# A change to a kernel

A Trainium2 kernel in raw Bass. Each change is traced through the code before it is run; then its result is given, and at the end why.

## The inputs

From the reference program:

~~~python
D_MODEL = 1024
BATCH = 1
SEQ = 256
DEPTH = 1
DA_HEADS = 4
DA_HD = 64
DA_WIDTH = DA_HEADS * 2 * DA_HD
ML_HEADS = 4
ML_HD = 128
ML_WIDTH = ML_HEADS * ML_HD
CONV_W = 4
CHUNK = 64
Q_BLOCK = 128
N_GROUPS = 4
EXPERTS_PER_GROUP = 8
TOP_K = 2
D_EXPERT = 256
EPS = 1e-6
IN_SIZES = (DA_WIDTH, DA_WIDTH, DA_WIDTH,
            2 * ML_WIDTH, ML_WIDTH, ML_WIDTH,
            2 * ML_HEADS,
            D_MODEL, D_MODEL)
N_IN = sum(IN_SIZES)
kernel_name = 'hybrid_diffattn_mlstm_hmoe_adaln'
_drawn_inputs = setup_inputs
def setup_inputs(seed: int = 0) -> dict:
    key = jax.random.key(seed)
    ks = jax.random.split(key, 32)
    L, D, G, E, F = DEPTH, D_MODEL, N_GROUPS, EXPERTS_PER_GROUP, D_EXPERT
    nrm = lambda k, shape, s: jax.random.normal(k, shape, jnp.float32) * s
    f_bias = jnp.broadcast_to(jnp.linspace(3.0, 6.0, ML_HEADS, dtype=jnp.float32), (L, ML_HEADS))
    b_if = jnp.concatenate([nrm(ks[5], (L, ML_HEADS), 0.1),
                            f_bias + nrm(ks[6], (L, ML_HEADS), 0.1)], axis=-1)
    return {
        'x': nrm(ks[0], (BATCH, SEQ, D), 1.0),
        'c': nrm(ks[1], (BATCH, D), 1.0),
        'w_ada': nrm(ks[2], (L, D, 6 * D), 0.5 * D ** -0.5),
        'b_ada': nrm(ks[3], (L, 6 * D), 0.01),
        'norm1': 1.0 + nrm(ks[4], (L, D), 0.02),
        'w_in': nrm(ks[7], (L, D, N_IN), D ** -0.5),
        'b_if': b_if,
        'conv_w': nrm(ks[8], (L, CONV_W, 2 * ML_WIDTH), CONV_W ** -0.5),
        'conv_b': nrm(ks[9], (L, 2 * ML_WIDTH), 0.01),
        'lam_q1': nrm(ks[10], (L, DA_HD), 0.1),
        'lam_k1': nrm(ks[11], (L, DA_HD), 0.1),
        'lam_q2': nrm(ks[12], (L, DA_HD), 0.1),
        'lam_k2': nrm(ks[13], (L, DA_HD), 0.1),
        'diff_norm': 1.0 + nrm(ks[14], (L, 2 * DA_HD), 0.02),
        'mlstm_norm': 1.0 + nrm(ks[15], (L, ML_HD), 0.02),
        'w_br_a': nrm(ks[16], (L, DA_WIDTH, D), DA_WIDTH ** -0.5),
        'w_br_m': nrm(ks[17], (L, ML_WIDTH, D), ML_WIDTH ** -0.5),
        'w_out': nrm(ks[18], (L, D, D), D ** -0.5),
        'norm2': 1.0 + nrm(ks[19], (L, D), 0.02),
        'w_rg': nrm(ks[20], (L, D, G), D ** -0.5),
        'b_rg': nrm(ks[21], (L, G), 0.01),
        'w_re': nrm(ks[22], (L, D, G * E), D ** -0.5),
        'b_re': nrm(ks[23], (L, G * E), 0.01),
        'w_e1': nrm(ks[24], (L, G, E, D, F), D ** -0.5),
        'w_e3': nrm(ks[25], (L, G, E, D, F), D ** -0.5),
        'w_e2': nrm(ks[26], (L, G, E, F, D), F ** -0.5),
        'norm_f': 1.0 + nrm(ks[27], (D,), 0.02),
    }
def setup_inputs(seed=0):
    import zlib
    import numpy as np
    out = dict(_drawn_inputs(seed))
    spreads = {}
    factors = {'b_ada': 4.398,
     'norm1': 6.064,
     'conv_b': 64.0,
     'lam_q1': 8.0,
     'lam_q2': 4.417,
     'diff_norm': 8.0,
     'mlstm_norm': 8.0,
     'norm2': 4.487,
     'b_rg': 8.0,
     'b_re': 8.0,
     'norm_f': 9.676}
    for name, (base, spread) in spreads.items():
        noise = np.random.default_rng([zlib.crc32(name.encode()), seed]).standard_normal(out[name].shape)
        drawn = base * np.exp(spread * noise) if base else spread * noise
        out[name] = __import__('jax').numpy.asarray(drawn.astype(out[name].dtype))
    for name, factor in factors.items():
        out[name] = (out[name] * factor).astype(out[name].dtype)
    return out
~~~

## The kernel

This version passes the check below. Parts that the changes do not touch are left out, as marked.

~~~python
from contextlib import ExitStack
import numpy as np
import concourse.bass as bass
from concourse import mybir
F32 = mybir.dt.float32
F32R = mybir.dt.float32r
I32 = mybir.dt.int32
U32 = mybir.dt.uint32
ALU = mybir.AluOpType
ACT = mybir.ActivationFunctionType
AX = mybir.AxisListType
P = 128
D, T = 1024, 256
KD, TT = D // P, T // P
HEADS, DA_HD = 4, 64
EPS = 1e-6
G, E, F = 4, 8, 256
NE = G * E
QUAD = 4
NQ = NE // QUAD
CAP = P // QUAD
# ... lines 22 to 26 left out
SLOTS = RING + HI + 1
UNIT = 2048
PART = 512
FIRST = 1536
ROWS, NROWS = {}, 0
for _name, _n in (("c", 8), ("norm1", 8), ("norm2", 8), ("b_ada", 48), ("conv_w", 32),
                  ("conv_b", 8), ("diff_norm", 1), ("mlstm_norm", 1)):
    ROWS[_name] = (NROWS, NROWS + _n)
# ... lines 35 to 58 stand in the diff
UP_UNITS = 8
QU = len(QUAD_UNITS)
# ... lines 61 to 63 left out
assert LOOP * QU % YSLOTS == 0 and NQ % LOOP == 0
TURNS = LOOP * QU // YSLOTS
# ... lines 66 to 77 stand in the diff
HT, QKT, GM, MQK, LATE, X_HOME, XN_HOME, ATT, OG = range(SLOTS, SLOTS + 9)
MOD_HOME = (RING - 2, RING - 1, GM, MQK, X_HOME, XN_HOME, ATT, QKT)
def place(n):
    kind, k = UNITS[n]
    if kind == "mod":
# ... lines 83 to 97 stand in the diff
                      ("b_r", (G + NE,)), ("w_r", (KD, G + NE)), ("slot", (TT, QUAD, CAP)), ("iota8", (TT, 8))):
    CONSTS[_name] = (NCONST, _shape)
    NCONST += int(np.prod(_shape))
NFRONT = CONSTS["alibi"][0]
def constants(inputs):
    out = np.zeros((P, NCONST), np.float32)
    def put(name, value):
        c0, shape = CONSTS[name]
        out[:, c0:c0 + int(np.prod(shape))] = np.broadcast_to(value, (P,) + shape).reshape(P, -1)
    i = np.arange(P)
    rows = [np.asarray(inputs[name], np.float32).reshape(-1, P) for name in ROWS]
# ... lines 109 to 115 left out
    w_r = np.concatenate([np.asarray(inputs["w_rg"])[0], np.asarray(inputs["w_re"])[0]], axis=1)
# ... lines 117 to 128 left out
def layouts(inputs):
    def rows(w, c0, n):
        k = w.shape[0] // P
        return w[:, c0:c0 + n].reshape(k, P, n).transpose(1, 0, 2).reshape(P, k * n)
    x, w_ada, w_in = inputs["x"][0], inputs["w_ada"][0], inputs["w_in"][0]
    src = {"in": (w_in, 256), "br_a": (inputs["w_br_a"][0], 512), "br_m": (inputs["w_br_m"][0], 512),
           "out": (inputs["w_out"][0], 256)}
# ... lines 136 to 143 stand in the diff
    out = {name: w.transpose(0, 2, 1, 3).reshape(NE, P, UNIT) for name, w in experts.items()}
    out["xT"] = x.T.reshape(KD, P, T).transpose(1, 0, 2).reshape(P, KD * T)
    out["x"] = x.reshape(TT, P, D).transpose(1, 0, 2).reshape(P, TT * D)
    out["mod"] = w_ada[:, 0:2 * D].T.reshape(2, KD, P, D).transpose(1, 2, 0, 3).reshape(KD, P, UNIT)
# ... lines 148 to 154 stand in the diff
    with ExitStack() as ctx:
        def sb(name, shape, dt=F32):
            return ctx.enter_context(nc.sbuf_tensor(name, [P] + list(shape), dt))
        def sem(name):
            return ctx.enter_context(nc.semaphore(name))
# ... lines 160 to 172 left out
        gm, merged_lo = both("gm", [KD, T])
# ... lines 174 to 177 left out
        o_att = sb("o_att", [4096])
# ... lines 179 to 187 left out
        ga = gm
        gm2 = mqk
        sc = att[:].rearrange("p (h c n) -> p h c n", h=HEADS, c=2)
        rest = raw[:].rearrange("p k n -> p (k n)")
# ... lines 192 to 194 left out
        gt1b = att[:, 0:1024]
        gt2b = att[:, 1024:2048]
        nfb = att[:, 2048:3072]
        yT, yT_hi = qkT, raw_r[:, :, 0:T]
        hT_hi = his_r[:, HI, :].rearrange("p (k n) -> p k n", k=KD)
# ... lines 200 to 206 stand in the diff
        pgate = spare[:, 256:512].rearrange("p (t e n) -> p t e n", t=TT, e=QUAD)
# ... lines 208 to 213 left out
        def K(name):
            c0, shape = CONSTS[name]
# ... lines 216 to 221 left out
        ident, ones, cols, w_r, b_r, lamv = K("ident"), K("ones"), K("cols"), K("w_r"), K("b_r"), K("lam")
# ... lines 223 to 225 left out
        def col(name, i=0, n=1):
            r0 = ROWS[name][0]
            return cols[:, r0 + i:r0 + i + n]
        small_at, small = [0], {}
        def S(name, n=1):
            if name not in small:
                small[name] = (small_at[0], n)
                small_at[0] += n
            a, n = small[name]
            return sm[:, a:a + n]
# ... lines 236 to 248 left out
        cs_b = ctx.enter_context(nc.psum_tensor("cs_b", [P, D], F32))
        bank += [cs_b[:, 0:512], cs_b[:, 512:1024]]
        bank_full = [sem(f"bank_full{i}") for i in range(8)]
        bank_free = [sem(f"bank_free{i}") for i in range(8)]
        def pb(job):
            return bank[BANK[job]]
        def full(job):
            return bank_full[BANK[job]], TURN[job] + 1
        def free(job):
            return bank_free[BANK[job]], TURN[job] + 1
        def filled(ins, job):
            ins.then_inc(bank_full[BANK[job]], 1)
        def release(ins, job):
# ... lines 262 to 269 stand in the diff
        names = ["sq", "std", "xn_r", "cs_r", "cols_r", "mod1", "mod_h", "gates", "gexp", "gln", "grows", "conv_out",
                 "mqk_r", "smax", "pexp", "a_r", "emn", "warg", "wexp", "pv", "h_sq", "var2", "std2", "hn_r", "var3", "std3",
                 "mod2", "wr_r", "merged", "lexp", "lam_e", "x2", "sq2", "var4", "std4", "x2n", "lg_r",
# ... lines 273 to 279 stand in the diff
            return place(n) if n < NPRE else ORDER[(n - NPRE) % XSLOTS]
        def landed_value(n):
            return 16 * sum(slot_of(m) == slot_of(n) for m in range(n + 1))
        def landed_total(i):
            return 16 * sum(slot_of(m) == i for m in range(NPRE + NU))
        def slot(i):
            if i < RING:
                return ring[:, i, :]
            if i < SLOTS:
                return his[:, i - RING, :]
            if i == LATE:
                return late[:, 0:UNIT]
            if i == OG:
                return o_att[:, 0:UNIT]
            if i == ATT:
                return att[:, 0:UNIT]
            return {HT: hT, QKT: qkT, GM: gm, MQK: mqk, X_HOME: x, XN_HOME: xn}[i][:].rearrange("p a n -> p (a n)")
        def unit(n, k):
            return slot(slot_of(n)).rearrange("p (k n) -> p k n", k=k)
        def hi(d):
            return his_r[:, d % HI, :]
        def spent(n):
# ... lines 302 to 307 stand in the diff
        def lows(d):
            return sum(w // PART for w in WIDTH[:d + 1])
        block = ctx.enter_context(nc.Block())
        @block.sync
        def _(sp):
            sp.dma_start(const[:, 0:NFRONT], t["const"][:, 0:NFRONT]).then_inc(const_in, 16)
            for i in range(2):
                sp.dma_start(hT[:, 4 * i:4 * i + 4, :].rearrange("p k n -> p (k n)"), t["xT"][:, 1024 * i:1024 * i + 1024]
                             ).then_inc((xT0_in, xT1_in)[i], 16)
            for n, (kind, k) in enumerate(UNITS):
                i = slot_of(n)
                held = [m for m in range(n) if slot_of(m) == i]
                if held:
                    sp.wait_ge(*spent(held[-1]))
                if kind == "block":
                    sp.dma_start(slot(i)[:, 0:FIRST], t["block"][k]).then_inc(landed[i], 16)
                    continue
                sp.dma_start(slot(i), t["mod"][k] if kind == "mod" else t["rest"][n - NFIRST]).then_inc(landed[i], 16)
                if n == NFIRST + 1:
                    sp.dma_start(const[:, NFRONT:NCONST], t["const"][:, NFRONT:NCONST]).then_inc(const2_in, 16)
                if n == NFIRST + 8:
                    sp.wait_ge(s["mod1"], MOD_HOME.index(X_HOME) + 1)
                    sp.dma_start(x[:].rearrange("p a n -> p (a n)"), t["x"]).then_inc(x_in, 16)
            def load(i, q, u):
# ... lines 332 to 334 left out
                sp.dma_start(slot(i), expert).then_inc(landed[i], 16)
# ... lines 336 to 341 stand in the diff
                    sp.wait_ge(s["x2n"], TT)
                    sp.wait_ge(s["y_set"], 1)
                else:
                    sp.wait_ge(*full(job))
                load(slot_of(NPRE + m), m // QU, m % QU)
            for m in range(XSLOTS, NU):
                sp.wait_ge(used, m - XSLOTS + 1)
                load(slot_of(NPRE + m), m // QU, m % QU)
            sp.wait_ge(s["flag_r"], 1)
            over = sp.value_load(flag[0:1, 0:1], min_val=0, max_val=1)
            with sp.If(over > 0):
                sp.wait_ge(used, NU)
                with sp.Fori(1, PASSES) as p:
                    with sp.Fori(0, NQ // LOOP) as r:
                        for m in range(LOOP * QU):
                            sp.wait_ge(used, (p * (NQ // LOOP) + r) * (LOOP * QU) + (m - YSLOTS + 1))
                            load(ORDER[m % YSLOTS], r * LOOP + m // QU, m % QU)
            for tt in range(TT):
                for c in range(2):
                    sl = slice(512 * c, 512 * c + 512)
# ... lines 362 to 365 left out
        def _(pool):
            pool.wait_ge(*full("ss"))
            pool.memset(vaug[:, :, :, P:P + 1], 1.0).then_inc(s["pads"], 1)
            for d, n in enumerate(DENSE):
                pool.wait_ge(s["w_hi"], d + 1)
                for c in range(0, WIDTH[d], PART):
                    sl = slice(c, c + PART)
# ... lines 373 to 375 left out
        def _(act):
            chain = [0]
            def link(ins):
                chain[0] += 1
                ins.then_inc(act_chain, 1)
                act.wait_ge(act_chain, chain[0])
# ... lines 382 to 419 left out
            def tap(i):
# ... lines 421 to 438 left out
            def values(i):
                act.wait_ge(s["pads"], 1)
                act.wait_ge(*full(f"mv{i}"))
                release(act.activation(vaug[:, :, 2 * i:2 * i + 2, 0:P],
                                       pb(f"mv{i}")[:].rearrange("p (t h n) -> p t h n", t=2, h=2), ACT.Copy), f"mv{i}")
# ... lines 444 to 473 left out
            act.wait_ge(*free("cols"))
            act.activation(S("emn", 8), S("ccol", 16)[:, 8:16], ACT.Exp).then_inc(s["emn"], 1)
            for h in range(HEADS):
                if h % 2:
                    act.wait_ge(*free(f"Mb{h // 2}"))
# ... lines 479 to 487 left out
            for i in range(4):
# ... lines 489 to 496 stand in the diff
                    ins = act.activation(o[:, tt, h * P:(h + 1) * P], pb(f"o{tt}")[:, h * P:(h + 1) * P], ACT.Square,
                                         accum_out=S("ms2", 8)[:, tt * 4 + h:tt * 4 + h + 1])
# ... lines 499 to 501 left out
            for i in range(4):
                act.wait_ge(*full(f"ga{i}"))
# ... lines 504 to 506 left out
            for h in range(HEADS):
                act.wait_ge(*free(f"num{h}"))
# ... lines 509 to 518 left out
            for i in range(2):
                act.wait_ge(*full(f"yaT{i}"))
                for dst in (yT, yT_hi):
                    ins = act.activation(dst[:, 2 * i:2 * i + 2, :], pb(f"yaT{i}")[:].rearrange("p (a n) -> p a n", a=2),
                                         ACT.Identity, scale=S("dgain", 1), bias=0.0)
# ... lines 524 to 530 stand in the diff
                release(act.activation(gm2[:, 2 * i:2 * i + 2, :], pb(f"gm{i}")[:].rearrange("p (a n) -> p a n", a=2),
                                       ACT.Sigmoid), f"gm{i}")
                split(23 + i)
            for i in range(2):
                act.wait_ge(*full(f"ymT{i}"))
# ... lines 536 to 541 left out
            for i in range(4):
                act.wait_ge(s["merged"], i + 1)
                act.activation(merged_hi[:, 2 * i:2 * i + 2, :], ga[:, 2 * i:2 * i + 2, :], ACT.Copy).then_inc(s["m_hi"], 1)
# ... lines 545 to 615 left out
        def _(dve):
            chain = [0]
            def link(ins):
                chain[0] += 1
                ins.then_inc(dve_chain, 1)
                dve.wait_ge(dve_chain, chain[0])
# ... lines 622 to 645 stand in the diff
                dve.wait_ge(landed[slot_of(n)], landed_value(n))
                w = slot(slot_of(n))[:, a * D:(a + 1) * D]
# ... lines 648 to 650 left out
            def modulated_low(k):
                dve.wait_ge(s["h_hi"], k + 1)
                dve.wait_ge(s["h_t"], k + 1)
                dve.tensor_tensor(hT_lo[:, k, :], tbuf[:, k % 2, :], hT_hi[:, k, :].bitcast(F32),
                                  ALU.subtract).then_inc(s["h_lo"], 1)
            def normalize(i):
                two = hT[:, 2 * i:2 * i + 2, :]
                dve.tensor_tensor(two, two, r1b.unsqueeze(1).to_broadcast([P, 2, T]), ALU.mult).then_inc(s["xn_r"], 1)
            dve.wait_ge(const_in, 16)
            dve.tensor_scalar(S("dgain", 1), col("diff_norm"), 1.0 - LAMBDA_INIT, None, ALU.mult)
            dve.scalar_tensor_tensor(out=S("nb", KD), in0=col("b_ada", 8, 8), scalar=1.0, in1=col("norm1", 0, 8),
                                     op0=ALU.add, op1=ALU.mult).then_inc(s["cols_r"], 1)
            dve.wait_ge(s["if_hi"], 1)
            dve.tensor_tensor(w_if_r[:, :, 8:16], K("w_if"), w_if_r[:, :, 0:8].bitcast(F32),
                              ALU.subtract).then_inc(s["if_hi"], 1)
            dve.wait_ge(xT1_in, 16)
            dve.tensor_tensor(squares[:, 6:8, :], hT[:, 6:8, :], hT[:, 6:8, :], ALU.mult).then_inc(s["sq_d"], 1)
            dve.wait_ge(*full("ss"))
# ... lines 669 to 672 left out
            dve.wait_ge(*full("cs0"))
            dve.wait_ge(*full("cs1"))
            modulation(0, 0)
            modulation(0, 1)
            for k in range(KD):
# ... lines 678 to 680 left out
                    modulation(k + 1, 0)
# ... lines 682 to 689 stand in the diff
                dve.wait_ge(*full(f"v{tt}"))
                release(dve.tensor_copy(v[:, tt, :], pb(f"v{tt}")[:]), f"v{tt}")
            dve.wait_ge(const2_in, 16)
# ... lines 693 to 696 left out
            B2, A2 = S("B2", KD), S("A2", KD)
            def gate_inputs():
                dve.wait_ge(*full("ifT"))
                release(dve.tensor_copy(grow[0:4, 0:2, :], pb("ifT")[0:4, :].rearrange("p (a n) -> p a n", a=2)), "ifT")
                dve.wait_ge(*free("ifT"))
# ... lines 702 to 723 left out
            def sums(h):
# ... lines 725 to 752 left out
            sums(0)
            sums(1)
# ... lines 755 to 767 stand in the diff
                job = f"Mb{h // 2}"
                dve.wait_ge(*full(job))
# ... lines 770 to 772 left out
                if h % 2:
                    release(ins, job)
                else:
# ... lines 776 to 786 stand in the diff
            link(dve.reciprocal(S("r2", 8), S("std2", 8)))
            for tt in range(TT):
                release(dve.tensor_tensor(o[:, tt, :].rearrange("p (h n) -> p h n", h=4),
# ... lines 790 to 800 stand in the diff
                dve.wait_ge(*full(job))
                release(dve.scalar_tensor_tensor(out=wts[h], in0=pb(job)[:, 0:384], scalar=P ** -0.5,
                                                 in1=wts[h], op0=ALU.mult, op1=ALU.mult), job)
            def hidden(h):
                job = f"num{h}"
                dve.wait_ge(*full(job))
# ... lines 807 to 813 left out
                for tt in range(TT):
                    ins = dve.scalar_tensor_tensor(out=osig[:, tt, h * P:(h + 1) * P], in0=nd[:, tt, 0:P],
# ... lines 816 to 823 stand in the diff
            decay(2)
            hidden(1)
# ... lines 826 to 833 stand in the diff
                view = osig[:, tt, :].rearrange("p (h n) -> p h n", h=4)
                dve.tensor_tensor(view, view, S("r3", 8)[:, 4 * tt:4 * tt + 4].unsqueeze(2).to_broadcast([P, 4, P]),
                                  ALU.mult).then_inc(s["hn_r"], 1)
            def y_low(name, i):
                dve.wait_ge(*free(f"y{name}T{i}"))
# ... lines 839 to 852 stand in the diff
                dve.tensor_tensor(merged_lo[:, two, :], ga[:, two, :], merged_hi[:, two, :].bitcast(F32),
                                  ALU.subtract).then_inc(s["m_lo"], 1)
            for i in range(4):
                job, view, va = f"brm{i}", gm2[:, 2 * i:2 * i + 2, :], ga[:, 2 * i:2 * i + 2, :]
                dve.wait_ge(*free(f"gm{i}"))
                dve.wait_ge(*full(job))
                release(dve.tensor_tensor(view, pb(job)[:].rearrange("p (a n) -> p a n", a=2), view, ALU.mult), job)
                dve.wait_ge(*free(job))
# ... lines 861 to 864 left out
            def residual(i):
                if i == 0:
                    dve.wait_ge(x_in, 16)
                dve.wait_ge(*full(f"wo{i}"))
# ... lines 869 to 872 left out
                release(dve.tensor_tensor(tv, pb(f"wo{i}")[:].rearrange("p (t n) -> p t n", t=2), g, ALU.mult), f"wo{i}")
# ... lines 874 to 880 stand in the diff
            dve.memset(outs2, 0.0).then_inc(s["o_dve"], 1)
# ... lines 882 to 884 left out
            dve.tensor_scalar(S("var4", TT), S("ms4s", TT), 1.0 / D, EPS, ALU.mult, ALU.add).then_inc(s["var4"], 1)
            dve.wait_ge(s["std4"], 1)
            own(dve.reciprocal(S("r4", TT), S("std4", TT)), "r4", 1)
            lg, g8 = R("lg", TT, 36), R("g8", TT, 8)
            link(dve.memset(g8, -3.0e38))
            dve.wait_ge(*full("lg"))
            release(dve.tensor_tensor(lg, pb("lg")[:, 0:72].rearrange("p (t n) -> p t n", t=2),
                                      S("r4", TT).unsqueeze(2).to_broadcast([P, TT, 36]), ALU.mult), "lg")
            dve.wait_ge(*free("lg"))
# ... lines 894 to 929 left out
            NX = NE + QUAD
            gate, rank = R("gate", TT, NX), R("rank", TT, NX)
            dve.wait_ge(*full("rank"))
            link(dve.scalar_tensor_tensor(out=rank[:, :, 0:NE], in0=pb("rank")[:, 0:2 * NE].rearrange("p (t n) -> p t n", t=2),
                                          scalar=1.0, in1=mask, op0=ALU.add, op1=ALU.mult))
            link(dve.tensor_scalar(rank[:, :, 0:NE], rank[:, :, 0:NE], -1.0, None, ALU.add))
# ... lines 936 to 942 stand in the diff
            link(dve.tensor_scalar(den, R("e2", TT), 1.0, None, ALU.add))
# ... lines 944 to 964 left out
                dve.tensor_tensor(pone[:], K("slot"), rank[:, :, at].unsqueeze(3).to_broadcast([P, TT, QUAD, CAP]),
                                  ALU.is_equal).then_inc(s["moe_chain"], 1)
# ... lines 967 to 969 left out
            def quad(q, it, b):
# ... lines 971 to 981 left out
                for c in range(2):
                    sl = slice(512 * c, 512 * c + 512)
# ... lines 984 to 1001 left out
            dve.wait_ge(nf_in, 16)
            for tt in range(TT):
# ... lines 1004 to 1007 left out
                dve.scalar_tensor_tensor(out=v5, in0=S("ms5", 4)[:, 2 * tt + 1:2 * tt + 2], scalar=1.0 / D, in1=m5,
                                         op0=ALU.mult, op1=ALU.add).then_inc(s["var5"], 1)
                dve.wait_ge(s["std5"], tt + 1)
                link(dve.reciprocal(r5, S("std5", TT)[:, tt:tt + 1]))
                for c in range(2):
                    sl = slice(512 * c, 512 * c + 512)
                    dve.scalar_tensor_tensor(out=x[:, tt, sl], in0=y_banks[2 * tt + c][:], scalar=r5, in1=nfb[:, sl],
# ... lines 1015 to 1061 stand in the diff
            def product(out, a, b, nk):
# ... lines 1063 to 1117 left out
            for k in range(KD):
# ... lines 1119 to 1123 left out
                pe.wait_ge(s["h_lo"], k + 1)
                first_pass(k, w_hi, hT_lo[:, k, :], False, False)
                pe.wait_ge(s["w_lo"], lows(k))
# ... lines 1127 to 1133 stand in the diff
                pe.matmul(ps[0:16, 0:T], w_if_r[:, k, :], hT_hi[:, k, :], start=(k == 0), stop=False, skip_group_check=True)
            for k in range(KD):
# ... lines 1136 to 1145 left out
            for h in range(HEADS):
                proj_T(f"ml{h}", hsrc, next_dense(8))
                if h == 0:
                    for i in range(4):
                        pe.wait_ge(*free(f"qk{i}"))
                scores(h)
            ps = take("ifT")
            pe.wait_ge(*free("if"))
            for g in range(2):
                ins = pe.matmul(ps[0:4, g * T:(g + 1) * T], K("stack")[0:16, 4 * g:4 * g + 4], grow[0:16, 2, :],
                                start=True, stop=True)
# ... lines 1157 to 1165 stand in the diff
                for j in range(3):
# ... lines 1167 to 1172 left out
            pe.wait_ge(const2_in, 16)
# ... lines 1174 to 1178 left out
            for i in range(2):
                ps = take(f"Mb{i}")
                for j in range(2):
# ... lines 1182 to 1188 stand in the diff
            def times_v(h):
                pe.wait_ge(*free(f"aT{h}"))
# ... lines 1191 to 1205 left out
            transpose_a(2)
            transpose_a(3)
# ... lines 1208 to 1215 stand in the diff
            for k in range(KD):
# ... lines 1217 to 1224 left out
            def numerator(h):
                ps = take(f"num{h}")
                pe.wait_ge(*free(f"ms{h}"))
                pe.wait_ge(*free("mv0"))
                pe.wait_ge(*free("mv1"))
                n = P + 1
                pe.matmul(ps[:, 0:n], wts[h][:, 0:P], vaug[:, 0, h, :], start=True, stop=True)
# ... lines 1232 to 1239 stand in the diff
            numerator(0)
# ... lines 1241 to 1246 left out
            for i in range(2):
                ps = take(f"yaT{i}")
                pe.wait_ge(*free("o0"))
                pe.wait_ge(*free("o1"))
# ... lines 1251 to 1266 left out
            for name, y0 in (("a", 0), ("m", 4)):
# ... lines 1268 to 1270 left out
                for u in range(2):
# ... lines 1272 to 1278 stand in the diff
                proj(f"wo{i}", merged_src, next_dense(8))
# ... lines 1280 to 1290 left out
            turn_x(0)
# ... lines 1292 to 1298 stand in the diff
                    for tt in range(TT):
# ... lines 1300 to 1302 left out
            for i in range(3):
                pe.wait_ge(*free(f"x2T{i}"))
                logits((2 * i, 2 * i + 1))
            turn_x(3)
            pe.wait_ge(*free("x2T3"))
            filled(logits((6, 7)), "lg")
            for job in ("x2T1", "wo3", "x2T2", "x2T3"):
                pe.wait_ge(*free(job))
            for tt in range(TT):
                for c in range(2):
# ... lines 1313 to 1320 stand in the diff
            tri = K("tri")
# ... lines 1322 to 1359 left out
            def up(w, r, j, b):
                half = slice(0, F) if w == "w1" else slice(F, 2 * F)
# ... lines 1362 to 1368 left out
            def down(r, j):
                wt = [arrived("w2", e, r, j) for e in range(QUAD)]
                for c in range(2):
                    for f in range(2):
                        for e in range(QUAD):
                            ins = pe.matmul(out_banks[c][e * CAP:(e + 1) * CAP, :], hidT[:, f, e * CAP:(e + 1) * CAP],
                                            wt[e][:, f, 512 * c:512 * c + 512], start=(f == 0), stop=(f == 1),
                                            tile_position=(0, e * CAP))
# ... lines 1377 to 1430 left out
~~~

## The check

Each version is built for the chip and then run in the instruction-level simulator with its race detector on. The run must end, and the outputs must be finite and agree with the reference within bounds. A version can fail by a data race, a semaphore race, a deadlock, NaN or inf, wrong values, a read of memory that it has not written, or a refusal by the build. The simulator fills memory that was never written with NaN and refuses most reads of bytes that still belong to an earlier tile.

## Change 1, to the kernel above

~~~diff
--- before.py
+++ after.py
@@ -35,24 +35,27 @@
     NROWS += _n
 C_Q, C_K, C_V, C_MQK, C_MV, C_MO, C_IF, C_GA, C_GM = 0, 512, 1024, 1536, 2560, 3072, 3584, 3592, 4616
 def unit_list():
-    def ada(i):
-        return [("ada", (i, k)) for k in range(0, KD, 2)]
+    def ada(*parts):
+        return [("ada", part) for part in parts]
     def w_in(c0, n):
         return [("in", c0 + 256 * i) for i in range(n)]
     units = [u for k in range(KD) for u in (("mod", k), ("block", k))]
-    units += w_in(C_MQK, 4) + w_in(C_MV, 2) + ada(3) + w_in(C_MO, 1) + ada(4) + w_in(C_MO + 256, 1)
-    units += w_in(C_GA, 1) + ada(2) + w_in(C_GA + 256, 3) + w_in(C_GM, 4)
-    units += [("br_a", 0), ("br_a", 512), ("br_m", 0), ("br_m", 512)] + ada(5)
+    units += w_in(C_MQK, 4) + w_in(C_MV, 2) + ada((3, 0)) + w_in(C_MO, 1) + ada((3, 1), (3, 2)) + w_in(C_MO + 256, 1)
+    units += ada((3, 3)) + w_in(C_GA, 1) + ada((4, 0), (4, 1)) + w_in(C_GA + 256, 1) + ada((4, 2), (4, 3))
+    for i, c0 in enumerate((C_GA + 512, C_GA + 768, C_GM, C_GM + 256, C_GM + 512, C_GM + 768)):
+        units += w_in(c0, 1) + ada((2, i) if i < 4 else (5, i - 4))
+    units += [("br_a", 0)] + ada((5, 2)) + [("br_a", 512)] + ada((5, 3)) + [("br_m", 0), ("br_m", 512)]
     units += [("out", 256 * i) for i in range(4)]
     return units
 def unit_jobs():
-    jobs = [name for k in range(KD) for name in (f"mod{k}", f"k{k}")]
-    jobs += ["ml0", "ml1", "ml2", "ml3", "mv0", "mv1"] + ["ada3"] * 4 + ["mo0"] + ["ada4"] * 4 + ["mo1", "ga0"] + ["ada2"] * 4
-    jobs += [f"ga{i}" for i in range(1, 4)] + [f"gm{i}" for i in range(4)]
-    return jobs + ["bra1", "bra3", "brm1", "brm3"] + ["ada5"] * 4 + [f"wo{i}" for i in range(4)]
+    jobs = [f"ml{i}" for i in range(4)] + ["mv0", "mv1", "mo0", "mo1"] + [f"ga{i}" for i in range(4)]
+    jobs += [f"gm{i}" for i in range(4)] + ["bra1", "bra3", "brm1", "brm3"] + [f"wo{i}" for i in range(4)]
+    jobs = iter(jobs)
+    return [None if kind in ("mod", "block", "ada") else next(jobs) for kind, _ in UNITS]
 UNITS = unit_list()
 NPRE = len(UNITS)
 NFIRST = 2 * KD
+ADA = [n for n, (kind, _) in enumerate(UNITS) if kind == "ada"]
 DENSE = [n for n, (kind, _) in enumerate(UNITS) if kind not in ("ada", "mod")]
 WIDTH = [FIRST if UNITS[n][0] == "block" else UNIT for n in DENSE]
 QUAD_UNITS = [(w, e) for w in ("w1", "w3", "w2") for e in range(QUAD)]
@@ -66,12 +69,13 @@
 NU = NQ * QU
 QUAD_POS = {u: i for i, u in enumerate(QUAD_UNITS)}
 FIRST_JOBS = ([("ss", 0), ("cs0", 6), ("cs1", 7)] + [(f"qk{i}", i) for i in range(4)] + [("v0", 4), ("v1", 5)])
-JOBS = (["if", "ml0", "s0", "s1", "ml1", "s2", "s3", "ml2", "s4", "s5", "ml3", "s6", "s7", "ifT", "mv0", "mv1", "ada3", "mo0",
-         "adaT3", "aT0", "aT1", "cols", "Mb0", "Mb1", "ada4", "mo1", "o0", "o1", "aT2", "aT3", "ga0", "adaT4", "ada2", "ga1",
-         "rb", "gt1b0", "gt1b1", "ms0", "ms1", "ga2", "num0", "ms2", "num1", "ms3", "ga3", "num2", "num3"]
+JOBS = (["if", "ml0", "s0", "s1", "ml1", "s2", "s3", "ml2", "s4", "s5", "ml3", "s6", "s7", "ifT", "mv0", "mv1", "mo0",
+         "aT0", "aT1", "cols", "Mb0", "Mb1", "mo1", "o0", "o1", "aT2", "aT3", "ga0", "ga1",
+         "rb", "ms0", "ms1", "ga2", "num0", "ms2", "num1", "ms3", "ga3", "num2", "num3"]
         + ["yaT0", "yaT1"] + [f"gm{i}" for i in range(4)] + ["ymT0", "ymT1"]
-        + [f"bra{i}" for i in range(4)] + [f"brm{i}" for i in range(4)]
-        + ["ada5", "wo0", "wo1", "wo2", "x2T0", "x2T1", "wo3", "x2T2", "lg", "x2T3", "gt2b0", "gt2b1", "rank"])
+        + [f"bra{i}" for i in range(4)] + [f"brm{i}" for i in range(4)] + ["gt1b0", "gt1b1"])
+TAIL = (("wo0", None), ("wo1", None), ("wo2", 6), ("x2T0", 7), ("x2T1", None), ("wo3", None), ("x2T2", None), ("lg", None),
+        ("x2T3", None), ("gt2b0", None), ("gt2b1", 6), ("rank", 7))
 UNIT_JOB = unit_jobs()
 def hi_slot(job):
     return RING + [UNIT_JOB[n] for n in DENSE].index(job) % HI
@@ -83,15 +87,19 @@
         return MOD_HOME[k]
     return k if kind == "block" else (RING - 2 + n - NFIRST) % RING
 LAST = [place(n) for n in range(NPRE - RING, NPRE)]
-RELEASES = [(LATE, "ymT1"), (LAST[0], "brm1"), (QKT, "brm3"), (LAST[1], "brm3")] + [(i, "ada5") for i in LAST[2:6]]
+RELEASES = [(LATE, "ymT1"), (LAST[0], "bra1"), (LAST[1], "sum15"), (LAST[2], "bra3"), (LAST[3], "sum16"), (LAST[4], "brm1"),
+            (QKT, "brm3"), (LAST[5], "brm3")]
 RELEASES += [(MQK, "merged"), (LAST[6], "wo0"), (LAST[7], "wo1"), (hi_slot("wo1"), "wo1"), (LAST[8], "wo2"),
              (hi_slot("wo2"), "wo2"), (LAST[9], "wo3"), (hi_slot("wo3"), "wo3"), (SLOTS - 1, "wo3"), (GM, "wo3"),
              (HT, "lg"), (OG, "sq2"), (X_HOME, "x2n")]
 ORDER = [i for i, _ in RELEASES]
 assert len(set(ORDER)) == XSLOTS
-BANK, TURN = {}, {}
-for _name, _bank in FIRST_JOBS + [(n, (6 + i) % 8) for i, n in enumerate(JOBS)]:
-    BANK[_name], TURN[_name] = _bank, sum(b == _bank for b in BANK.values())
+BANK, TURN, HELD = {}, {}, [0] * 8
+for _name, _bank in FIRST_JOBS + [(n, None) for n in JOBS] + list(TAIL):
+    if _bank is None:
+        _bank = sum(_n in JOBS or (_n, None) in TAIL for _n in BANK) % 6
+    BANK[_name], TURN[_name] = _bank, HELD[_bank]
+    HELD[_bank] += 1
 CONSTS, NCONST = {}, 0
 for _name, _shape in (("cols", (NROWS,)), ("ident", (P,)), ("ones", (P,)), ("w_if", (KD, 8)), ("b_if", (1,)),
                       ("stack", (8,)), ("alibi", (HEADS, 384)), ("mask", (384,)), ("lam", (4, DA_HD)), ("tri", (P,)),
@@ -136,8 +144,8 @@
     rest = []
     for kind, at in UNITS[NFIRST:]:
         if kind == "ada":
-            i, k0 = at
-            rest.append(rows(w_ada[k0 * P:(k0 + 2) * P], i * D, D))
+            c0 = at[0] * D + at[1] * 256
+            rest.append(w_ada[:, c0:c0 + 256].T.reshape(2, P, D).transpose(1, 0, 2).reshape(P, UNIT))
         else:
             rest.append(rows(src[kind][0], at, src[kind][1]))
     experts = {name: inputs[f"w_{name}"][0].reshape(NE, k, P, n) for name, k, n in (("e1", 8, F), ("e3", 8, F), ("e2", 2, D))}
@@ -148,7 +156,6 @@
     out["block"] = w_in[:, 0:FIRST].reshape(KD, P, FIRST)
     out["rest"] = np.stack(rest)
     out["const"] = constants(inputs)
-    out["gt1"], out["gt2"] = (inputs["b_ada"][0][i * D:(i + 1) * D] for i in (2, 5))
     out["norm_f"] = inputs["norm_f"]
     return {name: np.ascontiguousarray(w, dtype=np.float32) for name, w in out.items()}
 def build(nc, t, out):
@@ -200,7 +207,6 @@
         merged_hi = hT_hi
         sig, act_a, hid = tmp[:, 0, 0:F], tmp[:, 0, F:2 * F], tmp[:, 1, 0:F]
         hidT = WT[:].rearrange("p b n -> p (b n)")[:, 0:2 * P].rearrange("p (f n) -> p f n", f=2)
-        arow = sb("arow", [2, 256])
         rbias = sb("rbias", [G + NE])
         spare = const[:, CONSTS["alibi"][0]:CONSTS["alibi"][0] + 1024]
         pone = spare[:, 0:256].rearrange("p (t e n) -> p t e n", t=TT, e=QUAD)
@@ -262,8 +268,8 @@
             ins.then_inc(bank_free[BANK[job]], 1)
         y_banks = [pb(job) for job in ("x2T1", "wo3", "x2T2", "x2T3")]
         token_bank, up_bank, out_banks = pb("lg"), pb("gt2b0"), (pb("gt2b1"), pb("rank"))
-        x_in, xT0_in, xT1_in, const_in, const2_in, nf_in, gt1_in, gt2_in, out_done = (
-            sem(n) for n in ("x_in", "xT0_in", "xT1_in", "const_in", "const2_in", "nf_in", "gt1_in", "gt2_in", "out_done"))
+        x_in, xT0_in, xT1_in, const_in, const2_in, nf_in, out_done = (
+            sem(n) for n in ("x_in", "xT0_in", "xT1_in", "const_in", "const2_in", "nf_in", "out_done"))
         landed = [sem(f"landed{i}") for i in range(SLOTS + 9)]
         used = sem("used")
         dve_chain, act_chain = sem("dve_chain"), sem("act_chain")
@@ -273,7 +279,7 @@
                  "rexp", "mask_r", "flag_r", "pads", "sq5", "var5", "std5", "y_out",
                  "g_full", "g_evac", "pg_ready", "pt_full", "pt_evac", "sig_r", "hid_done", "hT_evac",
                  "o_dve", "scat", "act_end", "dve_end", "moe_chain", "y_full", "r_chain", "w_hi", "w_lo", "h_hi",
-                 "h_t", "y_set", "sq_d", "tap", "rz", "sc1", "k_done", "h_lo", "if_hi", "y_lo", "m_hi", "m_lo", "r4"]
+                 "h_t", "y_set", "sums", "gate_c", "sq_d", "tap", "rz", "sc1", "k_done", "h_lo", "if_hi", "y_lo", "m_hi", "m_lo", "r4"]
         s = {n: sem(n) for n in names}
         w_e = {"w1": t["e1"], "w3": t["e3"], "w2": t["e2"]}
         def slot_of(n):
@@ -302,6 +308,8 @@
             kind, k = UNITS[n]
             if kind == "mod":
                 return s["mod1"], k + 1
+            if kind == "ada":
+                return s["sums"], ADA.index(n) + 1
             if kind == "block":
                 return (s["k_done"], k + 1) if k < KD - 1 else full("v1")
             return full(UNIT_JOB[n])
@@ -336,6 +344,8 @@
             for m, (_, job) in enumerate(RELEASES):
                 if job == "merged":
                     sp.wait_ge(s["merged"], 4)
+                elif job[:3] == "sum":
+                    sp.wait_ge(s["sums"], int(job[3:]))
                 elif job == "sq2":
                     sp.wait_ge(s["sq2"], 1)
                 elif job == "x2n":
@@ -489,8 +499,6 @@
                 act.wait_ge(*free(f"ml{i}"))
                 pair = mqk[:, 2 * i:2 * i + 2, :].rearrange("p a n -> p (a n)")
                 act.activation(pair, pair, ACT.Silu).then_inc(s["mqk_r"], 1)
-            act.wait_ge(s["a_r"], 8)
-            act.dma_start(gt1b, t["gt1"].partition_broadcast(P)).then_inc(gt1_in, 16)
             for tt in range(TT):
                 act.wait_ge(*full(f"o{tt}"))
                 for h in range(HEADS):
@@ -524,7 +532,6 @@
                 release(ins, f"yaT{i}")
             act.wait_ge(*full("num2"))
             act.wait_ge(*full("num3"))
-            act.dma_start(gt2b, t["gt2"].partition_broadcast(P)).then_inc(gt2_in, 16)
             act.dma_start(nfb, t["norm_f"].partition_broadcast(P)).then_inc(nf_in, 16)
             for i in range(4):
                 act.wait_ge(*full(f"gm{i}"))
@@ -622,24 +629,11 @@
             def own(ins, name, n):
                 ins.then_inc(s[name], 1)
                 dve.wait_ge(s[name], n)
-            def rows(i):
-                dve.wait_ge(*full(f"ada{i}"))
-                if i in (2, 5):
-                    last = {2: "adaT4", 5: "adaT3"}[i]
-                    dve.wait_ge(*full(last))
-                release(dve.tensor_copy(arow[:, i % 2, :], pb(f"ada{i}")[:, 0:256]), f"ada{i}")
-            def columns(dst, i):
-                dve.wait_ge(*full(f"adaT{i}"))
-                turned = pb(f"adaT{i}")[:, 0:256].rearrange("p (j u r) -> p u j r", j=2, u=4)[:, :, :, 0]
-                release(dve.tensor_tensor(dst.rearrange("p (u j) -> p u j", u=4), turned,
-                                          col("b_ada", 8 * i, 8).rearrange("p (u j) -> p u j", u=4), ALU.add),
-                        f"adaT{i}")
-                dve.wait_ge(*free(f"adaT{i}"))
             def spread(dst, g):
                 for i in range(2):
                     job, sl = f"gt{g}b{i}", slice(512 * i, 512 * i + 512)
                     dve.wait_ge(*full(job))
-                    release(dve.tensor_tensor(dst[:, sl], pb(job)[:], dst[:, sl], ALU.add), job)
+                    release(dve.tensor_copy(dst[:, sl], pb(job)[:]), job)
             m1 = S("m1", 16)
             def modulation(k, a):
                 n = 2 * k
@@ -682,8 +676,17 @@
                 modulated_low(k)
                 if k < KD - 1:
                     modulation(k + 1, 1)
-            for i in range(2):
-                release(dve.memset(S("fence", 2)[:, i:i + 1], 0.0), f"cs{i}")
+            m2 = S("m2", 32)
+            def sums_of(i, u):
+                n = UNITS.index(("ada", (i, u)))
+                dve.wait_ge(landed[slot_of(n)], landed_value(n))
+                for a in range(2):
+                    w, at = slot(slot_of(n))[:, a * D:(a + 1) * D], 8 * (i - 2) + 2 * u + a
+                    ins = dve.tensor_tensor_reduce(w, w, cs_b[:], 1.0, 0.0, ALU.mult, ALU.add, m2[:, at:at + 1])
+                ins.then_inc(s["sums"], 1)
+                dve.wait_ge(s["sums"], ADA.index(n) + 1)
+            def columns(dst, i):
+                return dve.tensor_tensor(dst, m2[:, 8 * (i - 2):8 * (i - 1)], col("b_ada", 8 * i, 8), ALU.add)
             dve.wait_ge(*full("if"))
             release(dve.tensor_scalar(grow[0:16, 2, :], pb("if")[0:16, 0:T], K("b_if")[0:16, :], None, ALU.add), "if")
             for tt in range(TT):
@@ -755,13 +758,12 @@
             mix(0)
             sums(2)
             mix(1)
-            rows(3)
             gate_sums()
             sums(3)
             mix(2)
             mix(3)
-            columns(B2, 3)
-            dve.tensor_copy(S("B2_r", KD), B2).then_inc(s["mod2"], 1)
+            sums_of(3, 0)
+            sums_of(3, 1)
             dve.wait_ge(*full("cols"))
             release(dve.tensor_copy(S("ccol", 16), pb("cols")[:, 0:16]), "cols")
             def decay_arg(h):
@@ -776,11 +778,9 @@
                     ins.then_inc(s["warg"], 1)
             for h in range(HEADS):
                 decay_arg(h)
-            rows(4)
-            columns(A2, 4)
-            own(dve.scalar_tensor_tensor(out=A2, in0=A2, scalar=1.0, in1=col("norm2", 0, 8),
-                                         op0=ALU.add, op1=ALU.mult), "mod2", 2)
-            rows(2)
+            sums_of(3, 2)
+            sums_of(3, 3)
+            columns(B2, 3).then_inc(s["mod2"], 1)
             dve.wait_ge(s["h_sq"], 1)
             dve.tensor_scalar(S("var2", 8), S("ms2", 8), 1.0 / P, EPS, ALU.mult, ALU.add).then_inc(s["var2"], 1)
             dve.wait_ge(s["std2"], 1)
@@ -790,11 +790,15 @@
                                           pb(f"o{tt}")[:].rearrange("p (h n) -> p h n", h=4),
                                           S("r2", 8)[:, 4 * tt:4 * tt + 4].unsqueeze(2).to_broadcast([P, 4, P]),
                                           ALU.mult), f"o{tt}")
+            for u in range(4):
+                sums_of(4, u)
+            link(columns(A2, 4))
+            own(dve.scalar_tensor_tensor(out=A2, in0=A2, scalar=1.0, in1=col("norm2", 0, 8),
+                                         op0=ALU.add, op1=ALU.mult), "mod2", 2)
             dve.wait_ge(*full("rb"))
             release(dve.tensor_tensor(rbias[:], pb("rb")[:, 0:G + NE], b_r[:], ALU.add), "rb")
             dve.wait_ge(*free("rb"))
-            for k in range(KD):
-                dve.tensor_scalar(w_r[:, k, :], w_r[:, k, :], A2[:, k:k + 1], None, ALU.mult).then_inc(s["wr_r"], 1)
+            dve.tensor_tensor(w_r[:], w_r[:], A2.unsqueeze(2).to_broadcast([P, KD, G + NE]), ALU.mult).then_inc(s["wr_r"], 1)
             def decay(h):
                 dve.wait_ge(s["wexp"], h + 1)
                 job = f"ms{h}"
@@ -816,8 +820,6 @@
                                                    scalar=S("rd", 2)[:, tt:tt + 1], in1=osig[:, tt, h * P:(h + 1) * P],
                                                    op0=ALU.mult, op1=ALU.mult)
                 release(ins, job)
-            dve.wait_ge(gt1_in, 16)
-            spread(gt1b, 1)
             decay(0)
             decay(1)
             hidden(0)
@@ -826,8 +828,10 @@
             decay(3)
             hidden(2)
             hidden(3)
+            sums_of(2, 0)
             dve.wait_ge(s["h_sq"], 2)
             dve.tensor_scalar(S("var3", 8), S("ms3", 8), 1.0 / P, EPS, ALU.mult, ALU.add).then_inc(s["var3"], 1)
+            sums_of(2, 1)
             dve.wait_ge(s["std3"], 1)
             link(dve.reciprocal(S("r3", 8), S("std3", 8)))
             for tt in range(TT):
@@ -839,14 +843,22 @@
                 a = 2 * i + (4 if name == "m" else 0)
                 dve.tensor_tensor(yT_lo[:, a:a + 2, :], yT[:, a:a + 2, :], yT_hi[:, a:a + 2, :].bitcast(F32),
                                   ALU.subtract).then_inc(s["y_lo"], 1)
-            for name in ("a", "m"):
-                for i in range(2):
-                    y_low(name, i)
+            y_low("a", 0)
+            y_low("a", 1)
+            sums_of(2, 2)
+            sums_of(2, 3)
+            columns(S("G1", KD), 2).then_inc(s["gate_c"], 1)
+            y_low("m", 0)
+            y_low("m", 1)
             for i in range(4):
+                sums_of(5, i)
                 job, view = f"bra{i}", ga[:, 2 * i:2 * i + 2, :]
                 dve.wait_ge(*free(f"ga{i}"))
                 dve.wait_ge(*full(job))
                 release(dve.tensor_tensor(view, pb(job)[:].rearrange("p (a n) -> p a n", a=2), view, ALU.mult), job)
+            columns(S("G2", KD), 5).then_inc(s["gate_c"], 1)
+            for i in range(2):
+                release(dve.memset(S("fence", 2)[:, i:i + 1], 0.0), f"cs{i}")
             def merged_low(i):
                 two = slice(2 * i, 2 * i + 2)
                 dve.wait_ge(s["m_hi"], i + 1)
@@ -874,7 +886,8 @@
                 dve.wait_ge(*free(f"wo{i}"))
                 xv = x[:, :, 256 * i:256 * i + 256]
                 own(dve.tensor_tensor(xv, xv, tv, ALU.add), "x2", i + 1)
-            rows(5)
+            spread(gt1b, 1)
+            dve.wait_ge(*free("gt1b1"))
             for i in range(4):
                 residual(i)
             dve.memset(ptg[:, 1], 0.0).then_inc(s["pt_evac"], 1)
@@ -936,7 +949,6 @@
             dve.tensor_tensor(pone[:], K("slot"), rank[:, :, 0:QUAD].unsqueeze(3).to_broadcast([P, TT, QUAD, CAP]),
                               ALU.is_equal).then_inc(s["moe_chain"], 1)
             link(dve.tensor_scalar(rank[:, :, NE:NX], rank[:, :, 0:QUAD], -float(CAP), None, ALU.add))
-            dve.wait_ge(gt2_in, 16)
             spread(gt2b, 2)
             dve.wait_ge(s["rexp"], 3)
             den = R("den", TT)
@@ -1015,47 +1027,23 @@
                                              op0=ALU.mult, op1=ALU.mult).then_inc(s["y_out"], 1)
         @block.tensor
         def _(pe):
-            at = [0]
             def take(job):
                 if TURN[job]:
                     pe.wait_ge(bank_free[BANK[job]], TURN[job])
                 return bank[BANK[job]]
-            def next_unit(k):
-                n = at[0]
-                at[0] += 1
-                pe.wait_ge(landed[slot_of(n)], landed_value(n))
-                return unit(n, k)
-            def ada(i):
-                ps = take(f"ada{i}")
-                for k0 in range(0, KD, 2):
-                    w = next_unit(2)
-                    for k in range(k0, k0 + 2):
-                        for u in range(4):
-                            ins = pe.matmul(ps[32 * u:32 * u + 32, 0:256], S("cs", 8)[:, k:k + 1].to_broadcast([P, 32]),
-                                            w[:, k - k0, 256 * u:256 * u + 256], start=(k == 0), stop=(k == KD - 1),
-                                            tile_position=(0, 32 * u))
-                filled(ins, f"ada{i}")
-            def ada_turn(i):
-                ps = take(f"adaT{i}")
-                pe.wait_ge(*free(f"ada{i}"))
-                for j in range(2):
-                    ins = pe.transpose(ps[:, j * P:(j + 1) * P], arow[:, i % 2, j * P:(j + 1) * P], ident)
-                filled(ins, f"adaT{i}")
-            def ada_spread(i, g, half):
+            def gate_rows(g, half):
                 ps = take(f"gt{g}b{half}")
-                pe.wait_ge(*free(f"ada{i}"))
-                for j in range(2):
-                    u = 2 * half + j
-                    ins = pe.matmul(ps[:, j * 256:(j + 1) * 256], ident[:, 32 * u:32 * u + 1].to_broadcast([P, P]),
-                                    arow[:, i % 2, :], start=True, stop=True)
+                pe.wait_ge(s["gate_c"], g)
+                for j in range(4):
+                    k = 4 * half + j
+                    ins = pe.matmul(ps[:, j * P:(j + 1) * P], S(f"G{g}", KD)[:, k:k + 1].to_broadcast([P, P]), ident,
+                                    start=True, stop=True)
                 filled(ins, f"gt{g}b{half}")
             dense = [0]
             def next_dense(k):
                 d = dense[0]
                 dense[0] += 1
                 n = DENSE[d]
-                assert n == at[0]
-                at[0] += 1
                 pe.wait_ge(s["w_hi"], d + 1)
                 return hi(d).rearrange("p (k n) -> p k n", k=k), \
                     ring_r[:, slot_of(n), :].rearrange("p (k n) -> p k n", k=k), ((s["w_lo"], lows(d)),)
@@ -1127,7 +1115,7 @@
                 ins = first_pass(k, w_lo, hT_hi[:, k, :], False, k == KD - 1)
                 if k < 7:
                     ins.then_inc(s["k_done"], 1)
-            at[0], dense[0] = DENSE[KD - 1] + 1, KD
+            dense[0] = KD
             ps = take("if")
             pe.wait_ge(s["if_hi"], 2)
             for k in range(KD):
@@ -1157,9 +1145,7 @@
             filled(ins, "ifT")
             proj("mv0", hsrc, next_dense(8))
             proj("mv1", hsrc, next_dense(8))
-            ada(3)
             proj("mo0", hsrc, next_dense(8))
-            ada_turn(3)
             def transpose_a(h):
                 ps = take(f"aT{h}")
                 pe.wait_ge(s["a_r"], 2 * h + 2)
@@ -1182,7 +1168,6 @@
                     pick = ident[0:4, 2 * i + j:2 * i + j + 1].to_broadcast([4, P])
                     ins = pe.matmul(ps[:, j * T:(j + 1) * T], pick, grow[0:4, 3, :], start=True, stop=True)
                 filled(ins, f"Mb{i}")
-            ada(4)
             proj("mo1", hsrc, next_dense(8))
             pe.wait_ge(*free("v0"))
             pe.wait_ge(*free("v1"))
@@ -1208,8 +1193,6 @@
             gate_a(0)
             times_v(2)
             times_v(3)
-            ada_turn(4)
-            ada(2)
             gate_a(1)
             ps = take("rb")
             pe.wait_ge(s["mod2"], 1)
@@ -1232,8 +1215,6 @@
                 pe.matmul(ps[:, n:2 * n], wts[h][:, P:T], vaug[:, 0, h, :], start=True, stop=False)
                 filled(pe.matmul(ps[:, n:2 * n], wts[h][:, T:384], vaug[:, 1, h, :], start=False, stop=True),
                        f"num{h}")
-            ada_spread(2, 1, 0)
-            ada_spread(2, 1, 1)
             mscores(0)
             mscores(1)
             gate_a(2)
@@ -1272,7 +1253,8 @@
                     w = next_dense(4)
                     for i in range(2):
                         proj_T(f"br{name}{2 * u + i}", src, w, 2 * i, 4)
-            ada(5)
+            gate_rows(1, 0)
+            gate_rows(1, 1)
             pe.wait_ge(s["m_hi"], 4)
             merged_src = (lambda k: merged_hi[:, k, :], lambda k: merged_lo[:, k, :], ((s["m_lo"], 4),))
             def out_proj(i):
@@ -1292,7 +1274,7 @@
             turn_x(1)
             out_proj(3)
             turn_x(2)
-            pe.wait_ge(s["wr_r"], KD)
+            pe.wait_ge(s["wr_r"], 1)
             pl = take("lg")
             def logits(ks):
                 for k in ks:
@@ -1313,8 +1295,8 @@
                     ins = pe.matmul(y_banks[2 * tt + c][:], ident, x[:, tt, 512 * c:512 * c + 512], start=True, stop=False,
                                     skip_group_check=True)
             ins.then_inc(s["y_set"], 1)
-            ada_spread(5, 2, 0)
-            ada_spread(5, 2, 1)
+            gate_rows(2, 0)
+            gate_rows(2, 1)
             ps = take("rank")
             pe.wait_ge(s["mask_r"], 1)
             m = R("mask", TT, NE)
~~~

### Trace

1. Hunks in order.
- `unit_list`/`unit_jobs`: modulation weights become 256-column units spread among the dense ones; `ADA` is new.
- `JOBS`/`TAIL`: all ada jobs go; the rotation covers banks 0-5, while 6 and 7 stay with `cs0`, `cs1` until `TAIL`.
- `RELEASES`, `BANK`/`TURN`/`HELD`: new expert slot order, new bank formula.
- `layouts`: ada units transposed; `gt1`, `gt2` dropped. `arow`, `gt1_in`, `gt2_in` dropped; `sums`, `gate_c` added.
- `spent`, sync: ada slots released by `sums`.
- ACT: two broadcast DMAs and an `a_r` wait go.
- DVE: `sums_of`, new `columns`, a moved fence, one `w_r` multiply.
- PE: `ada*` go, `gate_rows` comes, the `wr_r` wait becomes 1.

2. Unit counts. After the 16 first units the new list has 4+2 dense, then (3,0), MO, (3,1), (3,2), MO, (3,3), GA0, (4,0), (4,1), GA1, (4,2), (4,3), six pairs, then br_a, (5,2), br_a, (5,3), br_m, br_m, four out: 40 units (j=0..39), as before. Dense non-block units number 24, and the job list has 4+2+2+4+4+4+4 = 24. Their order agrees, so `next(jobs)` never runs out.

3. Slots. `LAST` matched br_m, br_m, ada5 ×4, out ×4 before, ten entries, so RING is 10. The last ten are now br_a0, (5,2), br_a512, (5,3), br_m0, br_m512, out ×4. `ADA` order is 3,4,2,5, so (5,2) is the 15th and (5,3) the 16th. `LAST[1]` with "sum15" and `LAST[3]` with "sum16" fit; bra1, bra3, brm1, brm3 fit the others. The slot set is unchanged, so the assert on `ORDER` holds.

4. Banks. With index mod 6: if 0, ml0 1, s0 2, s1 3, ml1 4, s2 5; middle: o0 5, o1 0, ga0 3, rb 5, num0 3; end: brm3 1, gt1b0 2, gt1b1 3, wo0 4, wo1 5, wo2 6, x2T0 7, x2T1 0, wo3 1, x2T2 2, lg 3, x2T3 4, gt2b0 5, gt2b1 6, rank 7. `y_banks` are 0, 1, 2, 4; token 3; up 5; out 6, 7: all distinct. `HELD` counts earlier holders, so `TURN` for wo2 is 1 and its take needs one release of cs0.

5. Can anything write banks 6 or 7 while DVE reads `cs_b`? The releases are the fence memsets after `sums_of(5, 3)`, and each `sums_of` ends with `dve.wait_ge(s["sums"], ...)`, so all reads have finished. The first writers, wo2 and x2T0, wait in `take`. Bank collisions by bank and quadrant, which the Trainium skill's PSUM page warns of, do not occur here.

6. `sums_of` operands: `w` in SBUF and `cs_b` in PSUM, output in place in SBUF. The PSUM page allows one PSUM tensor input to VectorE, so this is legal. `m2` indices run 8*(i-2)+2u+a, from 0 to 31, inside 32. The host gives row a*128+p of columns c0..c0+255, so column 2u+a of the result is chunk k, matching `col("b_ada", 8 * i, 8)`. `columns` comes after the wait of the last sum, so the same-engine read is fenced. A reload of the slot waits `sums`.

7. Deadlock in the ring? Unit j needs unit j-10 spent. (3,0) is j=6, (3,1) j=8, (3,2) j=9, all waiting only on blocks; (3,3) j=11 waits ml1. (4,0) j=13 waits ml3, (4,1) j=14 mv0, (4,2) j=16 sums 1, (4,3) j=17 mo0. GA2 j=18 needs sums 2, (2,0) j=19 sums 3, GA3 j=20 mo1, (2,1) j=21 sums 4. Sums 1 to 4 come before DVE's `h_sq` wait, and sums 5 to 8 before its `rb` wait. No cycle in the printed code up to there.

8. Middle trip. GM3 j=28 needs ga2 and sums 8; br_a0 j=30 needs ga3 and sums 9 on the way; br_m0 j=34 needs gm1 and sums 11. ACT calls `split(23 + i)`, so split(26), br_m0, blocks ACT before ymT until sums 11. DVE reaches `sums_of(2, 2)` after `y_low("a", ...)`, which needs only yaT evacuations, earlier on ACT. Had it stood behind `y_low("m", ...)`, a cycle would exist; the printed order puts it ahead.

9. Last trip. br_m512 j=35 needs sums 12, issued before `y_low("m", 0)`. out j=37 and j=39 need sums 13, 14. (5,0) j=27 needs sums 8; (5,1) j=29 sums 9; (5,2) j=31 sums 10; (5,3) j=33 sums 11. DVE takes sum 13 before waiting bra0 and sum 14 after bra0; bra0 needs br_a0 only. Ends cleanly.

10. Start of PE: `take("if")` now waits bank 0 twice, for ss and qk0. ml0 needs qk1, and ml1 needs v0, which DVE frees straight after "if". The qk evacuations are in left-out lines; the old code already required all four free after ml0, before the scores. Nothing printed ties them to "if".

11. `gate_rows`: out[m,n] = sum over p of G[p,k]·ident[p,n] = G[n,k], 4×128 columns filling one bank, start and stop on each, nothing accumulates. `gate_c` 1 follows sum 12 and 2 follows sum 16, both signalled on the writing instruction. gt1b0 takes bank 2 after bra2 and gt1b1 bank 3 after bra3; DVE frees these before brm. Then `spread(gt1b, 1)` copies, and `free("gt1b1")` covers the reads in `residual`. The bias formerly added from DMA is now in `columns`.

12. gt2: PE fills banks 5 and 6, then rank in 7, with no wait on DVE's spread between. DVE waits rank first and spread later; no cycle.

13. Removed ACT wait `a_r` 8: the next ACT work waits `full("o0")`, which PE reaches only after every `transpose_a`, each waiting `2 * h + 2`. The write to `gt1b` in `att` now happens far later than before, behind PE's later jobs.

14. `wr_r`: one multiply over [P, 8, 36] with `A2` broadcast; its single increment meets `pe.wait_ge(s["wr_r"], 1)`. `mod2` is 1 after B2 and 2 after A2, and w_r is rewritten only after `free("rb")`.

15. `S("B2_r", KD)` is no longer written. Does rb read it? The rb matmul operands are in left-out lines. The copy carried the `mod2` increment because the former `columns` spent its own on a release, which fits a marker. Open. `sm` gains 32+8+8-8 columns and its width is not printed; also open.

16. Weighing: no fault appears in the printed lines. The riskiest new access is DVE's reading of `cs_b` long into the kernel; the fence release after sum 16 closes it. The riskiest order is split(26) against sum 11, closed by `sums_of(2, 2)` ahead of `y_low("m", 0)`. Left over are unseen readers of `B2_r` and the `sm` width. The forecast is a pass.

Verdict before the run: it passes the check (chance of passing: 77 in 100).

### Result

The version passed the check. It also gave the right result on a Trainium2 chip.

## Why change 1 passed

A near version failed with a data race:

~~~text
RaceCondition: Single-core race (core 0)
READ(o_att) without proper synchronization with prior op WRITE(o_att) which is DVE instruction #267, but this READ is only synchronized with DVE instructions through #266.
Prior Instruction I-1828 : DVE TensorCopy wait:S[bank_full2]>=11 out=[dt.float32@o_att_set+1024:[[4096, 128], [1, 512]]] in=[dt.float32@bank2_set:[[512, 128], [1, 512]]]  update:S[bank_free2]++1
Current Instruction I-1833 : DVE TensorTensor wait:S[bank_full4]>=11 out=[dt.float32@tmp_set:[[1024, 128], [1, 512]]] in=[dt.float32@bank4_set:[[512, 128], [1, 512]], dt.float32@o_att_set+1024:[[4096, 128], [0, 2], [1, 256]]] op=AluOpType.mult  update:S[bank_free4]++1
~~~

From that version to this one:

~~~diff
--- before.py
+++ after.py
@@ -888,4 +888,5 @@
                 own(dve.tensor_tensor(xv, xv, tv, ALU.add), "x2", i + 1)
             spread(gt1b, 1)
+            dve.wait_ge(*free("gt1b1"))
             for i in range(4):
                 residual(i)
~~~

The break point is the moved `spread(gt1b, 1)`. Its two `dve.tensor_copy` writes now come directly before `residual`, whose multiply reads `gt1b` on the same engine. The VectorE page of the Trainium skill bears on the case: the pipeline drain between instructions does not make a same-engine read-after-write safe, and AWS's compiler treats one as needing a semaphore. The simulator's message applies the same rule.

The added `dve.wait_ge(*free("gt1b1"))` supplies that wait. Each copy increments its bank's `bank_free`, and by the bank formula `gt1b0` is bank 2 and `gt1b1` bank 3. Waiting on the second, later copy also covers the first.

In the near version this line is missing. Its message names I-1828, the copy from bank 2, and I-1833, the multiply of bank 4 (`wo0`), which reads the first 256 of the 512 columns just written. The read was synchronized only through DVE instruction #266, while the write is #267. I-1833 waits on `bank_full4`, a PE increment that `gt1b`'s copies do not precede.

In the kernel before the change, `spread(gt1b, 1)` stood ahead of `decay(0)`. Later DVE waits on DVE increments, among them `dve.wait_ge(*free(job))` in the `brm` loop, lay between it and `residual`.

The trace in hindsight. The forecast was right. Step 11 holds the deciding fact in one clause: "`free("gt1b1")` covers the reads in `residual`". It does not test what happens without it, and step 16 ranks `cs_b` and `split(26)` as riskier.

The unit positions, `sums` values and banks recount correctly; the message confirms bank 2 for `gt1b0` and bank 4 for `wo0`.

Step 10 is false in "waits bank 0 twice": `take` makes one wait, for value 2. Step 9's "bra0 needs br_a0 only" is false: `proj_T` also takes `src`.

Step 13's order of `full("o0")` rests on left-out lines. The pass settles, for the simulator, the doubts on `B2_r`, the width of `sm` and the `qk` evacuations.

To carry over. When a DVE write is moved to stand directly before a DVE read of the same bytes, look between them for an explicit drain or a wait on the increment of that write or of a later DVE write; a wait on a PE increment that does not follow the write is not enough.
